# A change to a kernel

A Trainium2 kernel in Tile. Each change is traced through the code before it is run; then its result is given, and at the end why.

## The inputs

From the reference program:

~~~python
D_MODEL = 1024
BATCH = 1
SEQ = 2048
DEPTH = 1
DEC_BATCH = 8
DEC_SEQ = 8
PAST_LEN = 16384
PAGE_SIZE = 128
D_MIX = D_MODEL
HD_A = 64
H_A = (D_MIX // 2) // HD_A
PATTERNS = ((128, 1), (512, 4), (2048, 16))
MAX_WINDOW = max(w for w, _ in PATTERNS)
WIN_BUF = min(MAX_WINDOW, PAST_LEN)
H_B = 4
DV_B = (D_MIX - H_A * HD_A) // H_B
DK_B = DV_B // 2
GATE_RANK = 16
GLA_TAU = 16.0
CHUNK = 16
D_FF = 11 * D_MODEL // 4
CONV_W = 3
EPS = 1e-6
NEG = -1e30
SPLITS = (H_A * HD_A, H_A * HD_A, H_A * HD_A, H_B * DK_B, H_B * DK_B, H_B * DV_B, H_B * DV_B, GATE_RANK)
D_IN = sum(SPLITS)
kernel_name = "hymba_dilated_gla_convffn_step"
_drawn_inputs = setup_inputs
def setup_inputs(seed: int = 0) -> dict:
    key = jax.random.key(seed)
    ks = jax.random.split(key, 20)
    nrm = lambda k, shape, scale: jax.random.normal(k, shape, jnp.float32) * scale
    return {
        "x_prompt": nrm(ks[0], (BATCH, SEQ, D_MODEL), 1.0),
        "x_sample": nrm(ks[1], (DEC_BATCH, DEC_SEQ, D_MODEL), 1.0),
        "cache_k_win": nrm(ks[2], (DEPTH, DEC_BATCH, WIN_BUF, H_A, HD_A), 1.0),
        "cache_v_win": nrm(ks[3], (DEPTH, DEC_BATCH, WIN_BUF, H_A, HD_A), 1.0),
        "state_gla": nrm(ks[4], (DEPTH, DEC_BATCH, H_B, DK_B, DV_B), 1.0),
        "state_ffn_conv": nrm(ks[5], (DEPTH, DEC_BATCH, CONV_W - 1, D_FF), 1.0),
        "w_in": nrm(ks[6], (DEPTH, D_MODEL, D_IN), D_MODEL ** -0.5),
        "w_a2": nrm(ks[7], (DEPTH, GATE_RANK, H_B * DK_B), GATE_RANK ** -0.5),
        "b_a": 2.0 + nrm(ks[8], (DEPTH, H_B * DK_B), 0.5),
        "g_gla_norm": 1.0 + nrm(ks[9], (DEPTH, H_B, DV_B), 0.05),
        "w_o": nrm(ks[10], (DEPTH, D_MIX, D_MODEL), D_MIX ** -0.5),
        "g_pre_mix": 1.0 + nrm(ks[11], (DEPTH, D_MODEL), 0.05),
        "g_post_mix": 1.0 + nrm(ks[12], (DEPTH, D_MODEL), 0.05),
        "g_pre_ffn": 1.0 + nrm(ks[13], (DEPTH, D_MODEL), 0.05),
        "g_post_ffn": 1.0 + nrm(ks[14], (DEPTH, D_MODEL), 0.05),
        "w_up": nrm(ks[15], (DEPTH, D_MODEL, 2 * D_FF), D_MODEL ** -0.5),
        "conv_w": nrm(ks[16], (DEPTH, CONV_W, D_FF), CONV_W ** -0.5),
        "conv_b": nrm(ks[17], (DEPTH, D_FF), 0.02),
        "w_down": nrm(ks[18], (DEPTH, D_FF, D_MODEL), D_FF ** -0.5),
    }
def setup_inputs(seed=0):
    import zlib
    import numpy as np
    out = dict(_drawn_inputs(seed))
    spreads = {}
    factors = {'conv_b': 4.903}
    for name, (base, spread) in spreads.items():
        noise = np.random.default_rng([zlib.crc32(name.encode()), seed]).standard_normal(out[name].shape)
        drawn = base * np.exp(spread * noise) if base else spread * noise
        out[name] = __import__('jax').numpy.asarray(drawn.astype(out[name].dtype))
    for name, factor in factors.items():
        out[name] = (out[name] * factor).astype(out[name].dtype)
    return out
~~~

## The kernel

This version passes the check below. Parts that the changes do not touch are left out, as marked.

~~~python
from contextlib import ExitStack
from itertools import chain
import numpy as np
import concourse.bass as bass
import concourse.tile as tile
from concourse import mybir
from concourse._compat import with_exitstack
F32 = mybir.dt.float32
F32R = mybir.dt.float32r
I32 = mybir.dt.int32
AF = mybir.ActivationFunctionType
ALU = mybir.AluOpType
AX = mybir.AxisListType
D = 1024
KT = 8
S = 2048
NS = 64
T = S + NS
# ... lines 19 to 23 left out
H = 264
# ... lines 25 to 27 left out
    return bass.AP(tensor=ap.tensor, offset=ap.offset + off, ap=[list(ap.ap[0])] + [list(d) for d in dims])
class Layer:
    def __init__(self, ctx, tc, a):
        self.ctx, self.tc, self.nc, self.a = ctx, tc, tc.nc, a
        self.uid = 0
    def n(self, s):
        self.uid += 1
        return f"{s}_{self.uid}"
    def cload(self, name, shape, dt=F32):
# ... lines 37 to 42 left out
        self.ident = self.cload("ident", [128, 128])
# ... lines 44 to 53 left out
    def split(self, hi, lo, src, lo_eng="p", hi_eng="a"):
        nc = self.nc
        if hi_eng == "a":
            h = nc.scalar.activation(hi, src, AF.Copy)
        else:
            h = nc.vector.tensor_copy(hi, src)
        return h, (nc.gpsimd if lo_eng == "p" else nc.vector).tensor_tensor(lo, src, hi.bitcast(F32), op=ALU.subtract)
    def weight(self, src, shape, lo_eng="p"):
        nc, p = self.nc, self.wpool
        raw = p.tile(shape, F32, name=self.n("wr"), tag="wr", bufs=self.wb[0])
        nc.sync.dma_start(raw, src)
        hi = p.tile(shape, F32R, name=self.n("wh"), tag="wh", bufs=self.wb[1])
        lo = p.tile(shape, F32R, name=self.n("wl"), tag="wl", bufs=self.wb[1])
# ... lines 67 to 70 left out
        wh, wl = w
# ... lines 72 to 83 left out
    def rms_cols(self, ps, n, inv, nb, pool, name, eng="v"):
# ... lines 85 to 93 left out
        for _ in range(3):
# ... lines 95 to 98 left out
    def rms_bcast(self, ssq, w, out, pool, psum, tag, shape=(128, 512), bufs=None, gap=2, lead=0, eng="a", pin=False, more=None):
        nc = self.nc
        for _ in range(lead):
            yield
        nb, n = -(-w // 128), 128
        o = [min(128 * j, w - 128) for j in range(nb)]
        ps = psum.tile(list(shape), F32, name=self.n("pn"), tag=tag, bufs=bufs)
# ... lines 106 to 116 left out
        for _ in range(gap):
            yield
        for g in range(0, nb, 4):
            pb = psum.tile(list(shape), F32, name=self.n("pb"), tag=tag, bufs=bufs)
# ... lines 121 to 132 left out
    def pool(self, ctx, name, space=None, side="left"):
        kw = dict(space=space) if space is not None else dict(side=side)
        return ctx.enter_context(self.tc.tile_pool(name=name, bufs=1, reuse_waits="tile", **kw))
# ... lines 136 to 140 left out
        ssq = p.tile([128, self.W], F32, name=self.n("ssq"), tag="ssq", bufs=1)
        for k in range(KT):
            if c:
                r = p.tile([128, self.W], F32, name=self.n("raw"), tag="raw", bufs=self.rawb)
# ... lines 145 to 167 left out
        src = self.a["wt"][self.wseq.pop(0)].rearrange("p (k c) -> p k c", k=KT)
        wr, wh, wl = (self.wpool.tile([128, KT, 128], t, name=self.n(n), tag=n, bufs=self.wb[n != "wr"])
                      for n, t in (("wr", F32), ("wh", F32R), ("wl", F32R)))
# ... lines 171 to 195 left out
        xs = self.xnext = []
# ... lines 197 to 202 left out
                r = p.tile([128, self.W], F32, name=self.n("raw"), tag="raw", bufs=self.rawb)
# ... lines 204 to 206 left out
            hi = p.tile([128, self.W], F32R, name=self.n("xh"), tag="hl", bufs=self.hlb)
# ... lines 208 to 232 left out
    def sweeps(self):
        with ExitStack() as ctx, ExitStack() as c2:
# ... lines 235 to 288 left out
            self.ks = self.st.tile([128, 4, 64], F32, name="ks", bufs=1)
# ... lines 290 to 293 left out
            for i, c in enumerate((3, 0, 1, 2)):
                nxt = (0, 1, 2, None)[i]
                xg = None
                for ph, u in self.sweep_a(c):
# ... lines 298 to 309 left out
                    if ph == "v":
                        if u == 0:
                            if nxt is not None:
                                xg = self.xhat("a", nxt)
                            else:
# ... lines 315 to 318 left out
                                atp = self.at_prefetch()
# ... lines 320 to 349 left out
                w = tuple(self.wpool.tile(sh, F32R, name=self.n(n), tag=n, bufs=self.wb[1]) for n in ("wh", "wl"))
# ... lines 351 to 361 left out
    def vgemm(self, ps, xs, t0, m, wv):
        nc = self.nc
        for k in range(KT):
            wh, wl = wv[k // 4]
            xh, xl = xs[k]
# ... lines 367 to 374 left out
    def sweep_a(self, c):
        nc, a = self.nc, self.a
        xs = self.xnext
        u = 0
        for m in range(8):
            pr, isk = m // 2, m % 2
            wt = self.wget()
            for s0, n in self.subs(c):
# ... lines 383 to 385 left out
                if s0 == 0:
                    hi = self.st.tile([128, 512], F32R, name=self.n("qh"), tag="qh", bufs=2)
                    lo = self.st.tile([128, 512], F32R, name=self.n("ql"), tag="ql", bufs=2)
                src = ps[:, :npr]
# ... lines 390 to 432 left out
    def stile(self, tag):
# ... lines 434 to 436 left out
        shape, bufs = dict(smx=([128, 4], 2), sl=([128, 2], 2), son=([128, 128], 2), vnew=([8, 512], 2),
                           spt=([128, 11, 128], 1), ssb=([128, NKEY], 2), svp=([128, 4, 512], self.SB["svp"]),
                           skp=([128, 4, 512], self.SB["skp"]))[tag]
        return self.sp.tile(shape, F32, name=self.n(tag), tag=tag, bufs=bufs)
# ... lines 441 to 445 left out
    def samp_attn(self):
        nc, a, p, pp = self.nc, self.a, self.sp, self.spp
        pieces = ((0, 512), (512, 512), (1024, 256))
        for b in range(8):
# ... lines 450 to 469 left out
            l = self.stile("sl")
# ... lines 471 to 488 left out
            po = pp.tile([128, 512], F32, name=self.n("pso"), tag="pso", bufs=1)
# ... lines 490 to 537 left out
        def load(name, shape, dt=F32):
# ... lines 539 to 551 left out
        nc.sync.dma_start(self.gn, bass.AP(tensor=gn.tensor, offset=gn.offset, ap=[[0, 128], [1, 512]]))
# ... lines 553 to 562 left out
    def gla_decay(self, c, plr):
# ... lines 564 to 574 left out
        for i in range(2):
# ... lines 576 to 578 left out
            for z, s0, n in ((0, 0, 512), (1, 512, w - 512)):
# ... lines 580 to 582 left out
                sl = slice(s0, s0 + n)
# ... lines 584 to 602 left out
    def sweep_b(self, c):
        nc, a, g = self.nc, self.a, self.ga
        xs = self.xnext
        q, k, pend = [], [], []
# ... lines 607 to 687 left out
    def gla_p(self, blk, q, k):
        nc, g, pp = self.nc, self.ga, self.gpp
# ... lines 690 to 722 left out
    def gla_a(self, blk, tmp):
        nc, pp = self.nc, self.gpp
# ... lines 725 to 754 left out
    def gla_store(self, on, n, dst):
        nc, g, pp = self.nc, self.gp, self.gpp
# ... lines 757 to 764 left out
    def gla_o(self, c, vb, gb, held, Ec):
        nc, a, g, pp = self.nc, self.a, self.gp, self.gpp
        pend = None
        for blk in range(4):
            qh, khT, aT = held[blk]
            pg = pp.tile([128, 2, 512], F32, name=self.n("pgo"), tag="ga", bufs=2)
            po = pg[:, 0, :].rearrange("p (h e) -> p h e", h=4)
# ... lines 772 to 796 left out
            pend = (self.gla_norm(po, 128, gb[blk]), 128, a["mixb"][:, :, tok:tok + 128])
# ... lines 798 to 807 left out
    def gla_sample_prep(self):
        nc, g, gb, pp = self.nc, self.ga, self.gp, self.gpp
# ... lines 810 to 815 left out
        for i in range(2):
# ... lines 817 to 823 left out
            ks = g.tile([128, 64], F32, name=self.n("gsk"), tag="gsk", bufs=2)
            nc.scalar.activation(ks, B, AF.Exp, scale=-0.0625)
            nc.vector.tensor_tensor(ks, ks, k[i][:, 512:576], op=ALU.mult)
# ... lines 827 to 832 left out
            for hh in range(2):
                r = 64 * hh
                self.gate("a", nc.tensor.matmul(pa[:64, hh, 64 * i:64 * i + 64], qs[r:r + 64, :], ks[r:r + 64, :], start=True, stop=True))
            nc.tensor.transpose(pkt[:64, i * 128:i * 128 + 128], khf, self.ident)
# ... lines 837 to 841 left out
        pt = pp.tile([128, 4, 128], F32, name=self.n("pgT"), tag="gt", bufs=1)
        for h in range(4):
            nc.tensor.transpose(pt[:64, h, :64], am[:, h, :], self.ident[:64, :64])
# ... lines 845 to 848 left out
    def gla_sample(self, ctx):
        nc, a, pp = self.nc, self.a, self.gpp
        g = self.pool(ctx, "gls", side="right")
# ... lines 852 to 856 left out
        pg = pp.tile([128, 2, 512], F32, name=self.n("pgo"), tag="ga", bufs=2)
        po = pg[:, 0, :].rearrange("p (h e) -> p h e", h=4)
        pk = pg[:, 1, :]
        for i in range(2):
# ... lines 861 to 866 left out
            for bh in range(2):
                t = g.tile([128, 4, 128], F32, name=self.n("gs0"), tag="gs0", bufs=4)
                nc.sync.dma_start(t, a["s0"][i, :, 4 * bh:4 * bh + 4, :])
                s0.append(t)
            yield
            for hh in range(2):
                h = 2 * i + hh
                for b in range(8):
                    self.gate("o", nc.tensor.matmul(po[:64, h, :], qz[:, hh, b, :], s0[b // 4][:, b % 4, :],
                                     start=(b == 0), stop=False))
                self.gate("o", nc.tensor.matmul(po[:64, h, :], aT[:, h, :], v[:64, h * 128:h * 128 + 128], start=False, stop=True))
# ... lines 878 to 894 left out
        on = self.gla_norm(po, 64, gb[4])
        yield
        self.gla_store(on, 64, a["mixb"][:, :, S:S + 64])
        yield
    AB = dict(mst=((1, 1, 0, 1, 1, 1, 0, 1, 0, 0, 1, 1), (1, 1, 0, 1, 1, 1, 1, 1, 0, 1, 1, 1)), mid=3, qg=5, vsb=5, mq='p', klh=1, q=2, v=6, s=6, pt=4, op=5, ps=4, ppt=2, po=2, skew=(2, 3), man=(), ea=3, ed=5, mp=12, aa=(1, 4, 7, 9, 10), ms='pppp', mv=2, em=1)
# ... lines 900 to 902 left out
        return dict(s=self.nc.sync, a=self.nc.scalar, p=self.nc.gpsimd)[q]
    def at_prefetch(self):
        nc, a = self.nc, self.a
        self.pxpool = self.pool(self.tctx, "tpx", side="right")
        t = [self.px("atab") for _ in range(4)]
        am, se = a["amask"].rearrange("p i c -> p (i c)"), a["asel"].rearrange("p r c -> p (r c)")
        q = self.dq(self.AB["mq"])
        q.dma_start(t[0][:, :512], am[:, :512])
        q.dma_start(t[1][:, :256], am[:, 512:])
        q.dma_start(t[1][:, 512:520], a["asm"].rearrange("p i b -> p (i b)"))
        for i in range(2):
            q.dma_start(t[2 + i][:, :512], se[:, 512 * i:512 * i + 512])
        self.amk = [t[0][:, :256], t[0][:, 256:512], t[1][:, :256]]
        self.asel = [t[2 + i // 4][:, 128 * (i % 4):128 * (i % 4) + 128] for i in range(8)]
        self.asm = t[1][:, 512:520]
        self.aq = [self.pool(self.rctx, "atq", side="right"), None]
        for self.qk0 in self.at_load(0, ((0, 1),), "aa"):
            yield
    def attention(self):
# ... lines 922 to 928 stand in the diff
            sk = self.AB["skew"]
            ui = 0
            def drain(n):
                nonlocal pend
                new = fifo[-1 - sk[0]] if len(fifo) > sk[0] else None
                while len(fifo) > n and not (n and fifo[-1].i % 2):
                    un = fifo.pop(0)
                    un.t()
                    if not n and len(fifo) == 1:
                        end = fifo[0]
                        end.t()
                        for _ in pend or ():
                            pass
                        pend = self.at_merge(end.pr, end.ML, end.OP)
                        next(pend)
                    un.pv()
                    if not n and not fifo:
                        break
                    if un.last:
                        for _ in pend or ():
                            pass
                        pend = self.at_merge(un.pr, un.ML, un.OP)
                if new:
                    new.t()
            if self.AB['man']:
                eng = mybir.EngineType
                ctx.enter_context(self.tc.manual_schedule(engines={getattr(eng, e) for e in self.AB['man']}))
# ... lines 956 to 958 left out
            for _ in self.at_load(0, ((1, 2),), to=self.qk0):
                pass
            rest = self.at_load(0, ((2, 4),), to=self.qk0)
            self.qgn = []
            for _ in range(self.AB["qg"]):
                p.tile([128, 4, 128], F32R, name=self.n("aqg"), tag="aqg", bufs=self.AB["qg"])
# ... lines 965 to 970 left out
            for _ in range(2):
                p.tile([128, 512], F32, name=self.n("amo"), tag="amo", bufs=2)
            pre = iter(())
            for pr in range(4):
                if pr == 3:
# ... lines 976 to 978 left out
                nxt = self.at_load(pr + 1) if pr < 3 else iter(())
                ML, OP = [], []
                for pat in range(3):
                    base = 16 * (3 * pr + pat)
                    ml = p.tile([128, 16, 4], F32, name=self.n("aml"), tag=f"aml{pat}", bufs=2)
                    ML.append(ml)
                    OP.append(None)
                    for g in range(4):
                        if base // 4 + g + 2 < 48:
                            self.at_loadv(base // 4 + g + 2)
                        for _ in rest:
                            pass
                        po = [None]
                        nu = 1 if pat == 2 else 2
                        for u in range(nu):
                            fifo.append(AtUnit(self, pr, pat, g, u, nu, qk, base, ML, OP, po))
                            fifo[-1].i = ui
                            ui += 1
                            fifo[-1].qk_()
                            drain(sk[1])
                            if pat:
                                next(pre, None)
                            if pend and u == 0 and 4 * pat + g == self.AB["mid"]:
                                next(pend)
                                next(pend)
                        for _ in range(self.AB["mst"][pr == 3][4 * pat + g]):
                            pend and next(pend, None)
                        if 5 <= 4 * pat + g < 11:
                            self.qk0 = next(nxt, self.qk0)
# ... lines 1008 to 1013 stand in the diff
        a, p = self.a, self.aq[pr % 2]
        QS, KH, KL = to or ([], [], [])
        for c0, c1 in pieces:
            for h in range(2):
                hs = slice(64 * h, 64 * h + 64)
                for L, nm in ((QS, "qs"), (KH, "kh"), (KL, "kl")):
                    if not c0:
                        L.append(p.tile([128, 2048], F32R, name=self.n("a" + nm), tag="a" + nm, bufs=self.AB["q"]))
                    t = L[h].rearrange("p (c j) -> p c j", c=4).bitcast(F32)
                    src = a["%s%d" % (nm, pr)]
                    if L is QS:
                        self.dq(qs[0]).dma_start(t[:, c0:c1], src[c0:c1, hs].rearrange("c p z j -> (p z) c j"))
                    else:
                        for c in range(c0, c1):
                            s = src[c, hs]
                            self.dq(qs[c % 2]).dma_start(t[:, c], bass.AP(tensor=s.tensor, offset=s.offset,
                                                                          ap=[s.ap[0], [0, 2], s.ap[1]]))
                    yield QS, KH, KL
    def at_loadv(self, i):
        nc, e = self.nc, self.nc.gpsimd if i < 2 else self.nc.sync
        pr, pat, n = i // 12, i // 4 % 3, i % 4
        es = slice(128 * pr, 128 * pr + 128)
        vo = self.a["o_vp"]
        t = self.aq[1].tile([128, 4, 128], F32, name=self.n("av"), tag="av", bufs=self.AB["v"])
# ... lines 1038 to 1065 left out
    def line(self, ins):
        if self.atpo is not None:
            self.after(ins, self.atpo)
        self.atpo = ins
        return ins
    def at_gather(self, qk, pat, g):
        qg = []
        for h in range(2):
            t = self.ap.tile([128, 4, 128], F32R, name=self.n("aqg"), tag="aqg", bufs=self.AB["qg"])
            src = cap(qk[0][h], g, [[512, 4], [4, 128]]) if pat == 1 else cap(qk[0][h], 4 * g, [[1, 4], [16, 128]])
            self.line(self.nc.gpsimd.tensor_copy(t, src))
            qg.append(t)
        self.qgn.append(qg)
    def at_merge(self, pr, ML, OP):
        nc, p, pp, AB = self.nc, self.ap, self.app, self.AB
        sel, sm = self.asel, self.asm
        pm = pp.tile([128, 512], F32, name=self.n("pam"), tag="as" if pr == 3 else "ao", bufs=AB["ps" if pr == 3 else "po"])
# ... lines 1083 to 1088 left out
        if pr == 3:
            tm = self.aq[1].tile([128, 512], F32, name=self.n("atm"), tag="ass", bufs=AB["s"])
        else:
            tm = p.tile([128, 512], F32, name=self.n("atm"), tag="amo", bufs=2)
# ... lines 1093 to 1105 left out
        em, line = nc.vector, (lambda x: x) if pr == 3 else self.line
# ... lines 1107 to 1125 left out
        last = pr == 3
        def weights(z, cb):
            W = p.tile([128, 2 - z, 4, 128], F32, name=self.n("awb"), tag="awb%d" % (2 - z), bufs=2)
            if not last:
                n = 1024 - 512 * z
                for h in range(2):
                    nc.sync.dma_start(W[64 * h:64 * h + 64].rearrange("p i r e -> p (i r e)"),
                                      bass.AP(tensor=wd.tensor, offset=wd.offset + 1536 * (2 * cb + h) + 1024 * z,
                                              ap=[[0, 64], [1, n]]))
            return W
        sls = [slice(128 * cb, 128 * cb + 128) for cb in range(4)]
        if not last:
            yield
            pt = pp.tile([128, 512], F32, name=self.n("pab"), tag="ao", bufs=AB["po"])
            pti = nc.tensor.transpose(pt[:96, :128], awf, self.ident)
            self.after(pti, self.atpe)
            self.atpe = pti
            wt = p.tile([128, 512], F32, name=self.n("awt"), tag="amo", bufs=2)[:96, :128]
            self.evac(wt, pt[:96, :128], "v")
            wd = self.a["awd"][pr]
            line(nc.gpsimd.dma_start(wd, wt))
            yield
            nxt = weights(0, 0)
            yield
            for cb, sl in enumerate(sls):
                W, nxt = nxt, weights(0, cb + 1) if cb < 3 else weights(1, 0)
                for i in (1, 0):
                    line(nc.gpsimd.tensor_tensor(OP[i][:, :, sl], OP[i][:, :, sl], W[:, i], op=ALU.mult))
                line(nc.gpsimd.tensor_tensor(OP[1][:, :, sl], OP[1][:, :, sl], OP[0][:, :, sl], op=ALU.add))
                yield
            for cb, sl in enumerate(sls):
                W, nxt = nxt, weights(1, cb + 1) if cb < 3 else None
                line(nc.gpsimd.tensor_tensor(OP[2][:, :, sl], OP[2][:, :, sl], W[:, 0], op=ALU.mult))
                mo = p.tile([128, 512], F32, name=self.n("amo"), tag="amo", bufs=2)
                line(nc.gpsimd.tensor_tensor(mo.rearrange("p (m r) -> p r m", r=4),
                                             OP[1][:, :, sl], OP[2][:, :, sl], op=ALU.add))
                line(nc.gpsimd.dma_start(self.a["mixa"][:, pr, 512 * cb:512 * cb + 512], mo))
# ... lines 1163 to 1199 stand in the diff
        p, i = self.slots[ring][self.scnt[ring] % len(self.slots[ring])]
        self.scnt[ring] += 1
        return p.tile(shape, dt, name=self.n(name), tag=f"{ring}{i}", bufs=1)
    def ring(self, ring, right, left, pool, first=0, keep=0):
        self.slots[ring] = [(self.xpool, i) for i in range(right)] + [(pool, i) for i in range(right, right + left)] + [(self.npool, i) for i in range(right + left, right + left + keep) if keep]
        self.scnt[ring] = first
    def hl(self, dt=F32R):
        return tuple(self.slot("hl", [128, 2 * H], dt, n) for n in ("xh", "xl"))
# ... lines 1208 to 1214 stand in the diff
        return raw
    def ssq_add(self, ssq, src, w, first, eng="v"):
        nc = self.nc
        if first:
            nc.scalar.activation(ssq[:, :w], src, AF.Square)
        else:
            sq = self.t528("sq", "sq", 2)
            nc.scalar.activation(sq[:, :w], src, AF.Square)
            return (nc.gpsimd if eng == "p" else nc.vector).tensor_tensor(ssq[:, :w], ssq[:, :w], sq[:, :w], op=ALU.add)
    pnmm = pbmm = atpe = atpo = None
    lastmm, gk = None, "g"
    def gate(self, kind, ins):
        if kind in self.SB["gt"] and self.lastmm is not None:
            self.after(ins, self.lastmm)
    def after(self, b, a):
# ... lines 1230 to 1243 stand in the diff
                for n in ("hhl", "acc"):
                    for _ in range(8):
                        self.t528("bmo", n, 8)
                for i in range(2, 6):
# ... lines 1248 to 1264 stand in the diff
                            if done:
                                next(xp, None)
                            if c == 3 and m > 5 and len(self.xdone) < 3:
                                next(xl, None)
                            if posts and next(posts[0], self) is self:
                                posts.pop(0)
                                done += 1
                                if posts:
                                    next(posts[0])
                    for _ in nxt:
                        pass
                    posts.append(self.post(c, self.mot, self.ssq) if c < 3 else self.post_norm(c, self.mot, self.ssq))
                for _ in xp:
                    pass
                while len(self.xdone) < 3:
# ... lines 1280 to 1292 stand in the diff
            self.scnt["hl"] = 0
            for _ in xl:
                pass
            self.halo = p.tile([128, NF, 2], F32, name="halo")
            nc.vector.memset(self.halo, 0.0)
            self.sc = p.tile([128, NF, 8, 2], F32, name="sconv")
            nc.sync.dma_start(self.sc, a["sconv"])
            self.co = p.tile([128, NF, 8, 2], F32, name="cso")
            for c in range(4):
                pend = self.ffn(c, self.xnext, pend, self.post_late(3) if c == 1 else None)
            for _ in pend:
                pass
    def wo_pre(self):
# ... lines 1306 to 1320 stand in the diff
            yield
# ... lines 1322 to 1341 stand in the diff
                    nc.vector.tensor_copy(r[:, npr:w], self.mos[:, k, :])
            else:
                nc.sync.dma_start(r, a["mixb"][:, k - 4, t0:t0 + w])
            self.split(hi, lo, r, "v")
            xs[k] = (hi, lo)
            yield
    WORD = (4, 5, 6, 7, 0, 1, 2, 3)
# ... lines 1349 to 1355 stand in the diff
                if c == 0 and m:
                    self.wo_w(m)
                ps = [self.bank("pbo"), self.bank("pbo")]
                sbs[m] = [(ps[z][:, :H], z * H, H) for z in range(2)]
            wh, wl = self.wow[m]
            for k in ks:
                xh, xl = xs[k]
                for i, (ww, xx) in enumerate(((wh, xh), (wh, xl), (wl, xh))):
# ... lines 1364 to 1371 stand in the diff
                    part(m, (k,))
                    part(m + 1, (k,))
            elif c < 3 or m < KT - 2:
                part(m, self.WORD[-1:] if m in sbs else self.WORD)
            sb = sbs[m]
            o = self.t528("bmo", "acc" if c % 2 else "hhl", 8)
            for pz, s0, n in sb:
                self.evac(o[:, s0:s0 + n], pz, "a")
            self.ssq_add(self.ssq, o, w, m == 0)
            self.mot.append(o)
            yield
    def rms(self, ssq, w, rb, lead, gap=2, pin=False, more=None):
        return self.rms_bcast(ssq, w, rb, self.npool, self.psum, "g1", (128, 512), 8, gap, lead, pin=pin, more=more)
    def post(self, c, mot, ssq):
        nc, a = self.nc, self.a
        t0 = FCH[c][0]
        w = 2 * H
        rb = self.t528("brb", "rb", 2)
        yield from self.rms(ssq, w, rb, 1, 3, pin=True)
        ssq2 = self.t528("bssq2", "ssq", 2)
        yield
        for m in range(KT):
            r = self.bx.pop(0) if self.bx else self.px("bx")
            nc.sync.dma_start(r, a["xn"][:, m, t0:t0 + w])
            o = mot[m]
            nc.vector.scalar_tensor_tensor(o, o, self.gv[:, 1, m:m + 1], rb, op0=ALU.mult, op1=ALU.mult)
            nc.vector.tensor_tensor(o, r, o, op=ALU.add)
            if m:
                nc.sync.dma_start(a["x1"][:, m - 1, t0:t0 + w], mot[m - 1])
            self.ssq_add(ssq2, o, w, m == 0, "v")
            yield
        nc.sync.dma_start(a["x1"][:, KT - 1, t0:t0 + w], mot[KT - 1])
        rb2 = self.t528("brb", "rb", 2)
# ... lines 1405 to 1408 left out
    def post_norm(self, c, mot, ssq):
        t0 = FCH[c][0]
        w = 2 * H
        rb = self.t528("brb", "rb", 2)
        g = self.rms(ssq, w, rb, 1, 4, pin=True)
        for m in range(KT):
            self.nc.sync.dma_start(self.a["x1"][:, m, t0:t0 + w], mot[m])
            if m % 2:
                next(g, None)
                yield
        for _ in g:
# ... lines 1420 to 1422 left out
    def post_late(self, c):
# ... lines 1424 to 1426 left out
        rb = self.t528("brb", "rb", 2)
        nc.sync.dma_start(rb, a["rs2"][:, t0:t0 + w])
        ssq = self.t528("bssq2", "ssq", 2)
        for m in range(KT):
# ... lines 1431 to 1436 left out
            self.ssq_add(ssq, o, w, m == 0, "v")
            nc.sync.dma_start(a["x1"][:, m, t0:t0 + w], o)
            yield
        rb2 = self.t528("brb", "rb", 2)
        yield from self.rms(ssq, w, rb2, 6, 5, pin=True)
# ... lines 1442 to 1444 left out
    def xprep(self, c):
        nc, a = self.nc, self.a
        t0 = FCH[c][0]
        rb2 = self.t528("xrb", "xrb", 1)
        nc.sync.dma_start(rb2, a["rs2"][:, t0:t0 + 2 * H])
        u, v = slice(0, H), slice(H, 2 * H)
        xo = a["xst"][c]
        late = []
        def sub(o, x, y):
            self.after(nc.vector.tensor_tensor(o, x, y, op=ALU.subtract), self.lastmm)
        def put(r, i):
            if c:
                hi = self.px("xsh", F32R)
            else:
                hi = self.slot("wr", [128, 8, 128], F32R, "xsh").rearrange("p k c -> p (k c)")[:, :2 * H]
            nc.scalar.activation(hi, r, AF.Copy)
            lo = r.bitcast(F32R)
            self.after(nc.vector.tensor_tensor(lo, r, hi.bitcast(F32), op=ALU.subtract), self.lastmm)
            nc.scalar.dma_start(xo[i, 0], hi.bitcast(F32))
            late.append((xo[i, 1], lo.bitcast(F32)))
            if len(late) > 1:
                nc.scalar.dma_start(*late.pop(0))
        for k in range(4):
            r0, r1, r2 = self.raw(), self.raw(), self.raw()
# ... lines 1469 to 1490 left out
    def xload(self, c, first=()):
        xo = self.a["xst"][c]
        xs = self.xnext = {n: [None] * 4 for n in ("b11", "t1", "b21", "b22", "t2", "t3", "t4")}
        for i in (0, 1, 2, 4, 5, 6, 3, 7, 8, 9, 10, 11, 12, 13) if first else range(14):
            if first and i < 4:
                hi, lo = (p.tile([128, 2 * H], F32R, name=self.n("xh"), tag=f"hl{j}", bufs=1) for p, j in first[2 * i:2 * i + 2])
            else:
                hi, lo = self.hl()
# ... lines 1499 to 1505 left out
    PROD = ("b11", "b21", "t2", "t1", "t3", "b22", "t4")
    def wsrc(self, c, f, z):
        nc, a = self.nc, self.a
        wt = a["wst"][f // 2, z]
        lo, hi = slice(0, 4), slice(4, 8)
        cs = int(f < 4)
        g0, g1 = (self.wraw(a["wu"][2 * (f + j) + z], k0=4 * (j and c > cs)) for j in range(2))
        src = [g0[:, lo], g0[:, hi], None, None, None, None, g1[:, hi]]
# ... lines 1514 to 1530 left out
    def strassen(self, c, f, z, xs, pend, xp, o11, o12, o21, o22, mid=None):
        nc = self.nc
        ws = self.wsrc(c, f, z)
        pa, pb, pd, pe = (self.bank(n) for n in ("pfa", "pfb", "pfd", "pfe"))
        p1, u2, u4 = (self.spool.tile([128, H], F32, name=self.n(n), tag=n, bufs=b) for n, b in (("p1", 1), ("u2", 1), ("u4", 1)))
        add = lambda o, x, y: nc.vector.tensor_tensor(o, x, y[:, :H], op=ALU.add)
        for i, (bank, new, ev) in enumerate((
# ... lines 1538 to 1545 left out
            for k in range(4):
                xh, xl = xs[self.PROD[i]][k]
# ... lines 1548 to 1557 left out
    def down_w(self, m, f0, G):
        raw = self.wraw(self.a["wd"][m, :, f0 * 128:(f0 + G) * 128], G)
# ... lines 1560 to 1582 left out
    def conv(self, f, npr, gts, cts):
        nc, w, halo = self.nc, 2 * H, self.halo
        for j in range(2):
# ... lines 1586 to 1595 left out
            for tap in (1, 0):
                st = nc.vector.scalar_tensor_tensor(ct[:, :npr], gt[:, tap:tap + npr], self.cw[:, ff, tap:tap + 1],
# ... lines 1598 to 1607 left out
    def ffn(self, c, xs, pend, more=None):
        nc, a, p, sp = self.nc, self.a, self.npool, self.spool
# ... lines 1610 to 1617 left out
        for gi, G in enumerate(FG):
            hs = []
            for pi in range(G // 2):
# ... lines 1621 to 1634 left out
                for j in range(2):
                    nc.vector.tensor_tensor(cts[j], cts[j], ups[j], op=ALU.mult)
                    hi = self.t528("hh", "hhl", 8, F32R)
                    lo = self.t528("hl", "hhl", 8, F32R)
# ... lines 1639 to 1642 left out
            if (last or gi == (c == 0)) and pend is not None:
                for _ in pend:
                    pass
                pend, more = more, None
# ... lines 1647 to 1652 left out
        for _ in xp:
            pass
        for _ in self.xload(c + 1):
            pass
        for _ in down:
            pass
        return self.final(c, acc, self.fssq, 0, w)
    def ffn_end(self, c, acc, hs, f0, G):
# ... lines 1661 to 1668 left out
        pend = None
        for z in range(2):
            s0, n = z * H, H
            ssq = self.t528("fssq", "ssq", 2)
# ... lines 1673 to 1691 left out
            pend = fin
        return pend
    def final_end(self, c, acc, ssq, sq, z, fx):
# ... lines 1695 to 1700 left out
        def scale(m):
            st = nc.vector.scalar_tensor_tensor(ams[m], ams[m], self.gv[:, 3, m:m + 1], rb, op0=ALU.mult, op1=ALU.mult)
# ... lines 1703 to 1715 left out
    def final(self, c, acc, ssq, s0, w):
# ... lines 1717 to 1719 left out
        yield from self.rms(ssq, w, rb, 2, 6, pin=True)
        yield
        for m in range(KT):
# ... lines 1723 to 1725 left out
            st = nc.vector.scalar_tensor_tensor(am, am, self.gv[:, 3, m:m + 1], rb, op0=ALU.mult, op1=ALU.mult)
# ... lines 1727 to 1730 left out
    def run(self, stages):
        self.consts()
        with ExitStack() as ctx:
            mp = ctx.enter_context(self.tc.tile_pool(name="mix", bufs=1))
# ... lines 1735 to 1743 left out
class AtUnit:
    def line(self, mm):
        if self.L.atpe is not None:
            self.L.after(mm, self.L.atpe)
        self.L.atpe = mm
    def __init__(self, L, pr, pat, g, u, nu, qk, base, ML, OP, po):
        self.L, self.pr, self.pat, self.g, self.u, self.nu = L, pr, pat, g, u, nu
        self.qk, self.base, self.ML, self.OP, self.po = qk, base, ML, OP, po
# ... lines 1752 to 1754 left out
    def qk_(self):
        L = self.L
        nc, p1, pp, AB = L.nc, L.aq[1], L.app, L.AB
# ... lines 1758 to 1777 left out
        for h, (ps, info) in enumerate(scores):
            ssb = p1.tile([128, 512], F32, name=L.n("ass"), tag="ass", bufs=AB["s"])
# ... lines 1780 to 1788 left out
    def t(self):
        if self.pts is not None:
            return
        L = self.L
        nc, p1, pp, AB = L.nc, L.aq[1], L.app, L.AB
# ... lines 1794 to 1802 left out
            pt = p1.tile([128, 4, 128], F32, name=L.n("apt"), tag="apt", bufs=AB["pt"])
# ... lines 1804 to 1806 left out
    def pv(self):
        L = self.L
        nc, pp = L.nc, L.app
        if self.u == 0:
            self.po[0] = pp.tile([128, 4, 128], F32, name=L.n("pao"), tag="ao", bufs=L.AB["po"])
        if self.OP[self.pat] is None:
            self.OP[self.pat] = L.ap.tile([128, 4, 512], F32, name=L.n("aop"), tag="aop", bufs=L.AB["op"])
        po, op, g = self.po[0], self.OP[self.pat], self.g
        for j in range(len(self.pts[0][1])):
            for h in range(2):
                pt, tl = self.pts[h]
                blk, kb, st, sp = tl[j]
# ... lines 1819 to 1916 left out
def unpack_outputs(r):
# ... lines 1918 to 1923 left out
    ks = r["o_ks"].reshape(512, 64).T.reshape(1, 8, 8, 8, 64)
# ... lines 1925 to 1928 left out
def build(nc, arrays, stages="saf", ext_scratch=()):
# ... lines 1930 to 1934 left out
    with tile.TileContext(nc, **TCK) as tc:
        with tc.tile_pool(name="scratch", bufs=1, space=bass.MemoryType.DRAM) as dp:
# ... lines 1937 to 1950 left out
~~~

## The check

Each version is built for the chip and then run in the instruction-level simulator with its race detector on. The run must end, and the outputs must be finite and agree with the reference within bounds. A version can fail by a data race, a semaphore race, a deadlock, NaN or inf, wrong values, a read of memory that it has not written, or a refusal by the build. The simulator fills memory that was never written with NaN and refuses most reads of bytes that still belong to an earlier tile. Tile gives a tile its slot at its first write; tiles of one tag take their slots in the order in which the code first writes them, while other ready work may be reordered; a deadlock over slots is found when the kernel is built.

## Change 1, to the kernel above

~~~diff
--- before.py
+++ after.py
@@ -922,7 +922,8 @@
         with ExitStack() as ctx:
             self.aq[1] = self.pool(ctx, "at1")
             p = self.ap = self.pool(ctx, "at")
-            self.app = self.pool(ctx, "atp", bass.MemoryType.PSUM)
+            self.app = self.pool(self.tctx, "atp", bass.MemoryType.PSUM)
+            self.psum, self.bi = self, 0
             self.ev = 0
             pend = None
             fifo = []
@@ -1008,6 +1009,10 @@
             for _ in pre:
                 pass
             drain(0)
+            self.wog = self.wo(0, self.xnext)
+            for _ in range(2):
+                next(self.wog)
+                next(pend)
             for _ in pend:
                 pass
     def at_load(self, pr, pieces=((0, 4),), qs="ss", to=None):
@@ -1163,37 +1168,42 @@
                 yield
             return
         yield
-        j = 0
+        add = ALU.add
         for cb, sl in enumerate(sls):
             W = [weights(0, cb), weights(1, cb)]
             W = [W[0][:, 0], W[0][:, 1], W[1][:, 0]]
             for i in range(3):
-                tg, nb = (("apt", "ppt"), ("ao", "po"))[j % 2]
-                pb = pp.tile([128, 4, 128], F32, name=self.n("pab"), tag=tg, bufs=AB[nb])
+                pb = pp.tile([128, 4, 128], F32, name=self.n("pab"), tag="ao", bufs=AB["po"])
                 ab = W[i].rearrange("p r (h e) -> p r h e", h=2)
                 src = cap(aw, 24 * cb + 4 * i, [[1, 4], [12, 2], [0, 64]])
-                if j in AB['aa']:
+                if (3 * cb + i) % 3 < 2:
                     nc.scalar.copy(ab, src)
                 else:
-                    nc.gpsimd.tensor_scalar(ab, src, 1.0, 0.0, op0=ALU.mult, op1=ALU.add)
+                    nc.gpsimd.tensor_scalar(ab, src, 1.0, 0.0, op0=ALU.mult, op1=add)
                 for r in range(4):
-                    nc.tensor.transpose(pb[:, r, :], W[i][:, r, :], self.ident)
+                    tr = nc.tensor.transpose(pb[:, r, :], W[i][:, r, :], self.ident)
+                    if r == 0 and i == 0:
+                        self.after(tr, self.lastmm)
                 nc.vector.tensor_tensor(OP[i][:, :, sl], OP[i][:, :, sl], pb, op=ALU.mult)
-                j += 1
+            self.atpe = tr
             mo = self.aq[1].tile([128, 512], F32, name=self.n("amo"), tag="ass", bufs=AB["s"])
-            nc.vector.tensor_tensor(OP[1][:, :, sl], OP[0][:, :, sl], OP[1][:, :, sl], op=ALU.add)
-            e, le = (nc.vector, lambda x: x) if cb >= AB["mv"] else (nc.gpsimd, line)
-            le(e.tensor_tensor(mo.rearrange("p (m r) -> p r m", r=4),
-                               OP[1][:, :, sl], OP[2][:, :, sl], op=ALU.add))
-            line(nc.gpsimd.dma_start(self.a["mixa"][:, pr, 512 * cb:512 * cb + 512], mo))
-            if cb < 2:
-                if cb == 0:
-                    self.xnext[3] = self.hl()
-                o, m = ((0, 512), (512, 2 * H - 512))[cb]
-                self.split(*(t[:, o:o + m] for t in self.xnext[3]), mo[:, :m], "v")
-            if cb < 3:
-                yield
-        yield
+            if cb == 0:
+                self.xnext[3] = self.hl()
+                nc.vector.tensor_tensor(OP[1][:, :, sl], OP[0][:, :, sl], OP[1][:, :, sl], op=add)
+                nc.vector.tensor_tensor(mo.rearrange("p (m r) -> p r m", r=4), OP[1][:, :, sl], OP[2][:, :, sl], op=add)
+                self.split(*(t[:, :512] for t in self.xnext[3]), mo, "v")
+            else:
+                if cb == 1:
+                    t = self.aq[1].tile([128, 512], F32, name=self.n("amo"), tag="ass", bufs=AB["s"])[:, :2 * H - 512]
+                    o = lambda i: OP[i][:, :, 128:132]
+                    tv = t.rearrange("p (m r) -> p r m", r=4)
+                    nc.vector.tensor_tensor(tv, o(0), o(1), op=add)
+                    nc.vector.tensor_tensor(tv, tv, o(2), op=add)
+                    self.split(*(x[:, 512:] for x in self.xnext[3]), t, "v")
+                nc.gpsimd.tensor_tensor(OP[1][:, :, sl], OP[0][:, :, sl], OP[1][:, :, sl], op=add)
+                nc.gpsimd.tensor_tensor(mo.rearrange("p (m r) -> p r m", r=4), OP[1][:, :, sl], OP[2][:, :, sl], op=add)
+            nc.gpsimd.dma_start(self.a["mixa"][:, pr, 512 * cb:512 * cb + 512], mo)
+            yield
     def t528(self, name, tag, bufs, dt=F32):
         return self.npool.tile([128, 2 * H], dt, name=self.n(name), tag=tag, bufs=bufs)
     def slot(self, ring, shape, dt, name):
@@ -1208,7 +1218,7 @@
     def ftile(self, n, bufs):
         return self.spool.tile([128, 2 * H + 2 * (n == "gt")], F32, name=self.n(n), tag=n, bufs=bufs)
     def raw(self):
-        return self.xpool.tile([128, 2 * H], F32, name=self.n("br"), tag="raw", bufs=4)
+        return self.slot("raw", [128, 2 * H], F32, "br")
     def wraw(self, src, nk=8, k0=0):
         raw = self.slot("wr", [128, 8, 128], F32, "wr")
         self.nc.sync.dma_start(raw[:, k0:nk], src.rearrange("p (k c) -> p k c", k=nk)[:, k0:])
@@ -1230,14 +1240,17 @@
         self.tc.add_manual_dep(b.ins, a.ins.name, mybir.DependencyInfo(
             mybir.DependencyClass.NoSync, mybir.DependencyReason.DATA), reason="issue_after")
     def bank(self, name):
-        return self.psum.tile([128, 512], F32, name=self.n(name), tag="g1", bufs=8)
+        return self.tile([128, 512], F32, self.n(name))
+    def tile(self, shape, dt, name, tag=None, bufs=None):
+        tg, nb = (("as", "ps"), ("as", "ps"), ("apt", "ppt"), ("ao", "po"))[self.bi // 2 % 4]
+        self.bi += 1
+        return self.app.tile(shape, dt, name=name, tag=tg, bufs=self.AB[nb])
     def tail(self):
         nc, a = self.nc, self.a
         with ExitStack() as ctx:
             self.gk = "h"
             self.bx = [self.px("bx") for _ in range(4)]
             p = self.npool = self.pool(ctx, "tn")
-            self.psum = self.pool(ctx, "tps", bass.MemoryType.PSUM)
             posts = []
             with ExitStack() as c1:
                 self.spool = self.pool(c1, "tw")
@@ -1248,17 +1261,16 @@
                     p.tile([128, 8, 128], F32R, name=self.n("wh"), tag=f"w{i}", bufs=1)
                 self.ring("w", 2, 14, self.spool, 2)
                 self.slots["w"][2:6] = [(p, i) for i in range(2, 6)]
-                self.ring("hl", 8, 8, self.spool, 8, 8)
-                self.ring("wr", 3, 1, p, 1)
+                self.ring("hl", 16, 0, self.spool, 16, 8)
+                self.ring("wr", 0, 4, p)
+                self.slots["raw"].append((p, 3))
                 xp = self.xprep(0)
                 done = 0
                 kept = self.slots["hl"][16:]
                 xl, self.xdone = self.xload(0, kept), []
-                for _ in self.wo_x(0):
-                    pass
                 for c in range(4):
                     nxt = self.wo_x(c + 1) if c < 3 else iter(())
-                    for m, _ in enumerate(self.wo(c, self.xnext)):
+                    for m, _ in enumerate(self.wo(c, self.xnext) if c else self.wog):
                         if m >= 4:
                             next(nxt, None)
                         for j in range(3 if c % 2 else 2):
@@ -1280,13 +1292,11 @@
                     next(xl)
             pend = chain.from_iterable(posts)
             self.spool = self.pool(ctx, "tf")
-            for i in range(8, 16):
-                self.spool.tile([128, 2 * H], F32R, name=self.n("xh"), tag=f"hl{i}", bufs=1)
             for _ in range(2):
                 self.spool.tile([128, 3, 4, 128], F32, name=self.n("wt"), tag="wt", bufs=2)
             for i in range(6, 8):
                 self.spool.tile([128, 2, 512], F32R, name=self.n("ws"), tag=f"w{i}", bufs=1)
-            self.ring("hl", 8, 12, self.spool, 8)
+            self.ring("hl", 16, 4, self.spool)
             self.ring("w", 2, 6, self.spool)
             self.slots["w"][2:6] = [(p, i) for i in range(2, 6)]
             self.slots["hl"] += kept
@@ -1306,15 +1316,22 @@
         nc, a = self.nc, self.a
         self.xpool = self.pool(self.tctx, "tx", side="right")
         self.slots, self.scnt = {}, {}
-        for n, k in (("w", 2), ("hl", 8), ("wr", 3)):
+        for n, k in (("w", 2), ("hl", 16), ("raw", 3)):
             self.ring(n, k, 0, None)
         self.wow, self.xnext = [], [None] * KT
-        self.wo_w(0)
-        yield
-        for k in self.WORD[:3]:
+        hi, lo = (self.slot("w", [128, 8, 128], F32R, n) for n in ("wh", "wl"))
+        for j in range(2):
+            ks = slice(4 * j, 4 * j + 4)
+            r = self.raw()[:, :512].rearrange("p (k c) -> p k c", k=4)
+            nc.sync.dma_start(r, a["wo"][0].rearrange("p (k c) -> p k c", k=8)[:, ks])
+            for i, e in zip(self.split(hi[:, ks], lo[:, ks], r, "v"), self.atl):
+                self.after(i, e)
+            yield
+        self.wow.append((hi, lo))
+        for k in self.WORD[:7]:
             hi, lo = self.hl()
             r = self.raw()
-            nc.sync.dma_start(r, a["mixb"][:, k - 4, :2 * H])
+            nc.sync.dma_start(r, a["mixb"][:, k - 4, :2 * H] if k > 3 else a["mixa"][:, k, :2 * H])
             for i, e in zip(self.split(hi, lo, r, "v"), self.atl):
                 self.after(i, e)
             self.xnext[k] = (hi, lo)
@@ -1322,20 +1339,17 @@
     def wo_w(self, m):
         raw = self.wraw(self.a["wo"][m])
         hi, lo = (self.slot("w", [128, 8, 128], F32R, n) for n in ("wh", "wl"))
-        sp = self.split(hi, lo, raw, "v")
-        if not m:
-            for i, e in zip(sp, self.atl):
-                self.after(i, e)
+        self.split(hi, lo, raw, "v")
         self.wow.append((hi, lo))
     def wo_x(self, c):
         nc, a = self.nc, self.a
         t0 = FCH[c][0]
         w = 2 * H
         npr = min(w, S - t0)
-        xs = self.xnext = [None] * KT if c else self.xnext
-        for k in self.WORD if c else self.WORD[3:7]:
+        xs = self.xnext = [None] * KT
+        for k in self.WORD:
             hi, lo = self.hl()
-            r = self.spool.tile([128, w], F32, name=self.n("wx"), tag="wx", bufs=3) if c else self.raw()
+            r = self.spool.tile([128, w], F32, name=self.n("wx"), tag="wx", bufs=3)
             if k < 4:
                 nc.sync.dma_start(r[:, :npr], a["mixa"][:, k, t0:t0 + npr])
                 if npr < w:
@@ -1349,7 +1363,6 @@
     def wo(self, c, xs):
         nc, a = self.nc, self.a
         w = 2 * H
-        self.mot, self.ssq = [], self.t528("bssq", "ssq", 2)
         sbs = {}
         def part(m, ks):
             if m not in sbs:
@@ -1364,8 +1377,16 @@
                     for o, s0, n in sbs[m]:
                         self.lastmm = nc.tensor.matmul(o, ww[:, k, :], xx[:, s0:s0 + n], start=k == self.WORD[0] and i == 0,
                                                        stop=k == self.WORD[-1] and i == 2)
-        for m in range(3 if c == 0 else 0):
-            part(m, self.WORD[:-1])
+                        if self.atpe is not None:
+                            self.after(self.lastmm, self.atpe)
+                            self.atpe = None
+        if c == 0:
+            for ks in (self.WORD[:4], self.WORD[4:-1]):
+                part(0, ks)
+                yield
+            for m in (1, 2):
+                part(m, self.WORD[:-1])
+        self.mot, self.ssq = [], self.t528("bssq", "ssq", 2)
         for m in range(KT):
             if c == 3 and m == KT - 2:
                 for k in self.WORD:
~~~

### Trace

1. Hunks in order.
- Attention head: pool `atp` moves to `tctx`; `self.psum` becomes the layer itself, `bi` = 0.
- Attention tail: `wo(0)` is started and interleaved twice with the last merge.
- `at_merge`, pr 3: transposes use only PSUM tag `ao`; `xnext[3]` is built in cb 0 and cb 1; `atpe` and `lastmm` edges are added.
- `raw`: a ring `raw` replaces a tag with 4 bufs.
- `bank`/`tile`: PSUM tiles come from tags `as`, `apt`, `ao`; pool `tps` goes.
- `tail`: rings `hl`, `wr`, `raw` are rearranged and `wo_x(0)` goes.
- `wo_pre`: it loads the weight in two halves, then seven x tiles, `mixa` among them.
- `wo_w`, `wo_x`, `wo`: special cases for chunk 0 move; `mot`/`ssq` are set later.

2. PSUM count. `AB` has ps=4, ppt=2, po=2, which is 8 banks. `bi // 2 % 4` gives as, as, as, as, apt, apt, ao, ao, then repeats, so each tag is visited as often per cycle as it has bufs. `rms_bcast` calls `psum.tile(list(shape), F32, name=..., tag=tag, bufs=bufs)`, and the new `tile` accepts those names. Tile shape [128, 512] F32 is one bank. This closes.

3. Can the accumulating banks of `part(0, ...)` block the merge? They are two `as` tiles, of four. The pr 3 `pm` also has tag `as`, but it is allocated before the first printed pr 3 `yield`, so ahead of them. The transposes use `ao`, whose earlier holders are the `po` tiles of units already emitted. Each `pb` is read by the following `tensor_tensor` multiply. No wait points backward.

4. PE edges. The first matmul of `part(0, WORD[:4])` is put after `atpe` and clears it. In cb 0 the first transpose follows `lastmm`, already emitted, and `self.atpe = tr` is set. The second `next(wog)` is put after that transpose. All edges go from an earlier to a later PE instruction in program order, so no cycle arises.

5. `mot`/`ssq`. `t528` needs `npool`, which `tail` opens. The first two `next(self.wog)` stop at the two yields of `for ks in (self.WORD[:4], self.WORD[4:-1])`, before `self.t528("bssq", ...)`. The third resume is in `tail`, after `p = self.npool = ...`. This closes.

6. Slots. `hl` has 16 right slots; seven tiles in `wo_pre` take 14, and `xnext[3]` in cb 0 takes 14 and 15. `ring("hl", 16, 0, self.spool, 16, 8)` then starts at 16, in the eight kept slots of `npool`, and `kept = self.slots["hl"][16:]` is those eight. Ring `raw` has 3 slots until `(p, 3)` is appended. Right-side bytes: before, 2·4096 + 8·2112 + 3·4096 + 4·2112 = 45824; now 2·4096 + 16·2112 + 3·2112 = 48320. The pool total around it cannot be formed.

7. `xnext[3]` by hand. cb 0 writes columns 0:512 from `mo`. cb 1 computes `t` of 2·264 − 512 = 16 columns from `OP[i][:, :, 128:132]`, 4 r by 4 m, with the same `(m r)` layout. This happens after the three multiplies on `sl` 128:256 and before GpSimd overwrites `OP[1]`. All 528 columns are written. The GpSimd operands are SBUF. This closes.

8. New reads of `mixa` in `wo_pre`: `a["mixa"][:, k, :2 * H]` for k = 0, 1, 2, columns 0:528. Columns 512:528 belong to cb = 1, since each merge writes `512 * cb:512 * cb + 512`. For k = 0 and 1 the merges of pr 0 and 1 are finished: a new merge first runs `for _ in pend or (): pass`. For k = 2 the question is whether cb 1 of pr 2 is emitted before the read.

9. When the pr 2 merge starts. Each pr has 8 + 8 + 4 = 20 units, so pr 3 begins at i = 60. `drain(3)` pops only when the newest i is even: at i = 60 it pops 56 and 57, at i = 62 it pops 58 and 59. Unit 59 is the last unit of pr 2, so `pend = self.at_merge(...)` is made at i = 62, which is pr 3, pat 0, g 1, u 0, without a `next`.

10. Resumes of that merge, with row two of `mst`, (1,1,0,1,1,1,1,1,0,1,1,1). Index 1 gives resume 1; index 2 none; index 3 gives 2 and 3 from `mid`=3 and 4 from `mst`; indices 4, 5, 6, 7 give 5, 6, 7, 8; index 8 none; index 9 gives 9; 10 and 11 give 10 and 11. The merge stops at: 1 the first yield, 2 after the `awd` DMA, 3 after `weights(0, 0)`, 4 to 7 the first cb loop, 8 after `mixa` cb 0, 9 after `mixa` cb 1, 10 and 11 the rest. Eleven printed stops meet eleven resumes. An unseen yield earlier could only delay cb 1.

11. Resumes of `pre`: `if pat: next(pre, None)` fires per unit in pat 1 (8 units) and pat 2 (4 units). The new `wo_pre` stops twice for the weight halves, then at k = 4, 5, 6, 7, 0, 1, 2. Resume 1 and 2 are weights, 3 to 6 are k = 4..7, 7 is k = 0, 8 is k = 1. Those eight use up pat 1. Resume 9, k = 2, falls in pat 2, g 0, index 8.

12. Comparison. At index 8 the merge has had eight resumes, so `mixa[:, 2, 0:512]` is written, while `mixa[:, 2, 512:1024]` is emitted only at index 9. The DMA of `mixa[:, 2, :528]` is therefore issued in the code before the write of columns 512:528. Tile derives a read-after-write edge only from an earlier write; here it orders the later write behind the read. The old `wo_pre` read only `mixb`, and `mixa` for chunk 0 was read in `wo_x(0)` after the merge. Lines 976-978, where `pre` is set, are left out; only two or more extra idle resumes there would move k = 2 to index 10, past the write.

13. Consequence. Those 16 columns of the scratch hold the simulator's NaN fill. If nothing stops the load itself, `split` carries them into `xnext[2]`, and `part` multiplies them into every output feature for tokens 512 to 527 of chunk 0. The next norm and `x1` inherit NaN. No later instruction rewrites that x tile before use, because `wo_x(0)` is gone.

14. Weighing. Banks, slots, PE order and `xnext[3]` close. The one fault is the k = 2 load, met on every schedule since it lies in program order: 16 columns come from DRAM before they are written. It should appear as NaN rather than a race, as Tile orders both accesses, only the wrong way round. The remaining doubt is the unprinted setup of `pre`.

Verdict before the run: it produces NaN or inf (chance of passing: 27 in 100).

### Result

The version produced NaN or inf.

~~~text
NonfiniteError: d_mixa_73 has 2048 nan elements, 3.0303030303030303%
~~~

## Trying a fix

Step 12 found this. The 2048 NaN elements of `d_mixa_73` are 3.03 % of 67584, or 128 partitions by 528 columns: 16 columns, those from 512 on. A repair must put the k = 2 load behind the cb 1 store; delaying the load leaves the merge schedule unchanged.

~~~diff
--- before.py
+++ after.py
@@ -1330,4 +1330,7 @@
         self.wow.append((hi, lo))
         for k in self.WORD[:7]:
+            if k == 2:
+                yield
+                yield
             hi, lo = self.hl()
             r = self.raw()
~~~

Two idle stops move the k = 2 load from resume 9 to resume 11 of `pre`, at index 10, while the cb 1 store of pr 2 is emitted at index 9. Eleven stops fit in the twelve resumes, and ring order stays the same. A later `self.atl` edge is the small new risk. The larger one is a second fault in the rearranged tail rings, which the NaN would have hidden. Chance of passing: 74 in 100.

The patched version passed the check.

The pass confirms that the k = 2 load read columns 512:528 too early, and that nothing behind it fails the check; the patched version was not run on a chip. The two stops cure the fault by count alone, and give up two resumes of lead for the k = 2 load. Raising index 8 of the second `mst` row would not serve alone, as `next(pre, None)` comes first there; raising index 2 might, untried.

## Why change 1 failed

Tile orders a read behind the writes that stand earlier in the code; a write that comes later only waits for the read. The earlier kernel was protected because `wo_pre` read only `mixb`, and `wo_x(0)` took chunk 0's `mixa` after the merges. One idle `yield` would not do, because `next(pre, None)` precedes the `mst` resumes within an index. By the code, a chip would load stale scratch bytes into sixteen tokens (not run).

The trace in hindsight. Steps 9 to 12 decided it and hold. Steps 10 to 12 rested on left-out lines: a yield of `at_merge` before the printed ones, and the setup of `pre`. The result shows cb 0 of the slice written and cb 1 not at the load, as counted. If `at_merge` has no unprinted yield, that rules out two or more idle resumes of `pre`; a single one would give the same failure. The closures in steps 2 to 7 on banks, slots and PE edges fit the pass of the patched version.

To carry over. In straight code, a load must stand in the code after every write that should feed it, since Tile there never makes a read wait for a write that comes later in the code. Where the load and the writes sit in interleaved generators, count the resumes of both at each index and compare the exact columns written with those read.
